# A change to a kernel

A Trainium2 kernel in raw Bass. Each change is traced through the code before it is run; then its result is given, and at the end why.

## The inputs

From the reference program:

~~~python
D_MODEL = 1024
BATCH = 1
SEQ = 1024
DEPTH = 1
DEC_BATCH = 1
DEC_SEQ = 512
PAST_LEN = 128
RWKV_HEAD = 64
RWKV_WIDTH = D_MODEL // 2
RWKV_HEADS = RWKV_WIDTH // RWKV_HEAD
DECAY_LORA = 64
ICLR_LORA = 64
GATE_LORA = 128
GN_EPS = 64e-5
MLA_HEADS = 8
QK_NOPE = 64
QK_ROPE = 32
V_HEAD = 64
Q_LORA = 768
KV_LORA = 256
ROPE_THETA = 10000.0
Q_BLOCK = 128
N_GROUPS = 4
EXPERTS_PER_GROUP = 8
N_EXPERTS = N_GROUPS * EXPERTS_PER_GROUP
TOP_K = 2
D_EXPERT = 256
MOE_BLOCK = 128
N_BRANCHES = 2
EPS = 1e-6
RWKV_COLS = 3 * RWKV_WIDTH + 2 * DECAY_LORA + 2 * ICLR_LORA + GATE_LORA
MLA_COLS = Q_LORA + KV_LORA + QK_ROPE
GATE_COLS = N_BRANCHES * D_MODEL
IN_COLS = RWKV_COLS + MLA_COLS + GATE_COLS
RWKV_SPLITS = (RWKV_WIDTH, 2 * RWKV_WIDTH, 3 * RWKV_WIDTH,
               3 * RWKV_WIDTH + DECAY_LORA, 3 * RWKV_WIDTH + 2 * DECAY_LORA,
               3 * RWKV_WIDTH + 2 * DECAY_LORA + ICLR_LORA,
               3 * RWKV_WIDTH + 2 * DECAY_LORA + 2 * ICLR_LORA)
~~~

The reference program's inputs, by name, type and shape:

~~~text
x_prompt: float32 [1, 1024, 1024]
x_sample: float32 [1, 512, 1024]
c_prompt: float32 [1, 1024]
c_sample: float32 [1, 1024]
w_ada: float32 [1, 1024, 6144]
b_ada: float32 [1, 6144]
norm1: float32 [1, 1024]
w_in: float32 [1, 1024, 5024]
shift_mu: float32 [1, 2, 1920]
decay_w0: float32 [1, 2, 512]
decay_up: float32 [1, 2, 64, 512]
iclr_a0: float32 [1, 2, 512]
iclr_up: float32 [1, 2, 64, 512]
gate_up: float32 [1, 128, 512]
k_k: float32 [1, 512]
k_a: float32 [1, 512]
r_k: float32 [1, 8, 64]
gn_w: float32 [1, 512]
gn_b: float32 [1, 512]
w_o_rwkv: float32 [1, 512, 1024]
q_a_norm: float32 [1, 768]
w_uq: float32 [1, 768, 768]
kv_a_norm: float32 [1, 256]
w_uk: float32 [1, 256, 512]
w_uv: float32 [1, 256, 512]
q_nope_norm: float32 [1, 64]
q_rope_norm: float32 [1, 32]
k_nope_norm: float32 [1, 64]
k_rope_norm: float32 [1, 32]
w_o_mla: float32 [1, 512, 1024]
b_merge: float32 [1, 2048]
w_out: float32 [1, 1024, 1024]
norm2: float32 [1, 1024]
w_rg: float32 [1, 1024, 4]
b_rg: float32 [1, 4]
w_re: float32 [1, 1024, 32]
b_re: float32 [1, 32]
w13: float32 [1, 32, 1024, 512]
w2: float32 [1, 32, 256, 1024]
~~~

## The kernel

This version passes the check below. Parts that the changes do not touch are left out, as marked.

~~~python
from contextlib import ExitStack
import numpy as np
import concourse.bass as bass
from concourse import mybir
ALU = mybir.AluOpType
ACT = mybir.ActivationFunctionType
AX = mybir.AxisListType
F32 = mybir.dt.float32
I32 = mybir.dt.int32
U32 = mybir.dt.uint32
F32R = mybir.dt.float32r
P = 128
# ... lines 13 to 15 left out
TOK = sum(SEQS)
TT = TOK // P
NB = 512
NT = TOK // NB
# ... lines 20 to 45 left out
class Scope:
# ... lines 47 to 53 left out
    def sb(self, name, shape, dt=F32):
        return self.ctx.enter_context(self.nc.sbuf_tensor(name, shape, dt))
    def ps(self, name, shape, dt=F32):
        return self.ctx.enter_context(self.nc.psum_tensor(name, shape, dt))
# ... lines 58 to 60 left out
def col(consts, name, k=0, n=None):
# ... lines 62 to 67 left out
def keep_busy(nc, consts, out, n):
    for _ in range(n):
        nc.tensor.matmul(out, consts["ident"][:], consts["p_end"][:].rearrange("p d f n -> p (d f n)"), start=True, stop=True)
# ... lines 71 to 81 left out
def modulation_and_norm(nc, dram, consts, h_hi, h_lo):
# ... lines 83 to 85 left out
    with ExitStack() as ctx:
# ... lines 87 to 138 left out
        def _(pool):
# ... lines 140 to 147 left out
            nc.gpsimd.tensor_tensor(first["low"][0][:], first["raw"][:, 0], first["high"][0][:].bitcast(F32), ALU.subtract).then_inc(first["split"][0], 1)
# ... lines 149 to 195 left out
        def _(act):
# ... lines 197 to 214 left out
            def high(t):
                act.wait_ge(m["h_act"], t + 1)
                act.wait_ge(m["h_dve"], t + 1)
                nc.scalar.copy(h_hi[:, :, toks(t)], h[:, t % 2]).then_inc(m["h_hi"], 1)
            def keep_parts(t):
# ... lines 220 to 222 left out
                nc.scalar.copy(parts[:, t % 2], ps_mod[:, t % 2]).then_inc(m["parts_kept"], 1)
# ... lines 224 to 240 left out
        def _(dve):
# ... lines 242 to 267 left out
            def low(t):
                dve.wait_ge(m["h_hi"], t + 1)
                V.tensor_tensor(h_lo[:, :, toks(t)], h[:, t % 2], h_hi[:, :, toks(t)].bitcast(F32), ALU.subtract).then_inc(m["h_lo"], 1)
# ... lines 271 to 300 left out
CH = 64
RF = 4
# ... lines 303 to 305 left out
def project_in_and_operands(nc, dram, consts, h_hi, h_lo):
    L, R = SEQS
    W = TOK + 1
    starts = (1, 513, L + 2)
    with ExitStack() as ctx:
# ... lines 311 to 337 left out
        ps = s.ps("ps_in", [P, 2, NT, NB])
# ... lines 339 to 402 left out
        def _(pool):
            def split(i, b):
# ... lines 405 to 409 left out
                nc.gpsimd.tensor_tensor(w_lo[b][:], w[:, b], w_hi[b][:].bitcast(F32), ALU.subtract).then_inc(w_split[b], 1)
# ... lines 411 to 415 left out
            def k_parts(t):
# ... lines 417 to 421 left out
                nc.gpsimd.tensor_tensor(k1[:], k, kka[:], ALU.subtract).then_inc(m["kd_parts"], 1)
# ... lines 423 to 443 left out
        def _(pe):
# ... lines 445 to 463 left out
            def spread_inverse(t):
                pe.wait_ge(m["inv_ready"], t + 1)
# ... lines 466 to 498 left out
        def _(act):
            def copy(i, b, n):
                c = 2 * i + b
                act.wait_ge(full[b][n], i + 1)
                if n == 0 and c >= 2:
                    act.wait_ge(mixed, c - 1)
                if shifted(c):
                    nc.scalar.copy(row[:, b, starts[n]:starts[n] + NB], ps[:, b, n]).then_inc(copied[b], 1)
                else:
                    g = c - N_SHIFTED
                    nc.scalar.activation(row[:, b, NB * n:NB * n + NB], ps[:, b, n], ACT.Tanh, bias=consts["half_merge"][:, g:g + 1], scale=0.5).then_inc(copied[b], 1)
            def store(c):
                act.wait_ge(mixed, c + 1)
                if shifted(c):
                    act.dma_start(dram["p_t"][c, :, 0:L], mix[:, 0:L]).then_inc(mix_stored, 16)
                    act.dma_start(dram["p_t"][c, :, L:TOK], mix[:, L + 1:W]).then_inc(mix_stored, 16)
# ... lines 515 to 558 left out
            for i in range(PAIRS):
# ... lines 560 to 568 left out
                copy(i, 0, 2)
                if t >= 0:
                    exponentials(t, 0)
                copy(i, 1, 0)
# ... lines 573 to 575 left out
                copy(i, 1, 1)
# ... lines 577 to 581 left out
                copy(i, 1, 2)
# ... lines 583 to 585 left out
        def _(dve):
            step = Chain(dve, own)
            prev, nxt = COLS["mu_prev"][0], COLS["mu_next"][0]
            def mix_rows(i, b):
# ... lines 590 to 593 left out
                if shifted(c):
                    step(nc.vector.tensor_scalar(mix[:], row[:, b, 1:1 + W], mu_c[:, c:c + 1], None, ALU.mult))
                    step(nc.vector.scalar_tensor_tensor(out=mix[:], in0=row[:, b, 0:W], scalar=consts["cols"][:, c + prev:c + prev + 1],
                                                        in1=mix[:], op0=ALU.mult, op1=ALU.add))
                    nc.vector.scalar_tensor_tensor(out=mix[:], in0=row[:, b, 2:2 + W], scalar=consts["cols"][:, c + nxt:c + nxt + 1],
# ... lines 599 to 601 left out
            def inverse_norm(t):
                dve.wait_ge(m["sqrt_ready"], t + 1)
                step(nc.vector.tensor_scalar(inv8[0:2 * RF], inv8[0:2 * RF], 1e-12, None, ALU.max))
                nc.vector.reciprocal(inv8[0:2 * RF], inv8[0:2 * RF]).then_inc(m["inv_ready"], 1)
# ... lines 606 to 611 left out
            def exponents(t, d):
# ... lines 613 to 617 left out
                if d == 0:
# ... lines 619 to 621 left out
                    step(nc.vector.tensor_tensor(chunked(e_in[d][:]), chunked(cum[:]), total, ALU.subtract))
                    nc.vector.tensor_tensor(e_ex[d][:], e_in[d][:], th_w[d][:], ALU.subtract).then_inc(m["e_ready"], 1)
                else:
                    step(nc.vector.tensor_tensor_scan(flat(e_ex[d]), reset[:], flat(th_w[d]), 0.0, ALU.mult, ALU.add))
                    nc.vector.tensor_tensor(e_in[d][:], th_w[d][:], e_ex[d][:], ALU.subtract).then_inc(m["e_ready"], 1)
# ... lines 627 to 662 left out
HEADS = 8
BLK = 32
LEVELS = 5
def wkv_scan(nc, dram, consts):
    with ExitStack() as ctx:
        s = Scope(nc, ctx)
        H = HEADS
        N = TT
        RUNS = ((0, SEQS[0] // P), (SEQS[0] // P, TT))
        AR, BK, LB = 3, 3, 3
        mask = s.sb("tri_mask", [P, 2, 3, CH])
        lmask = s.sb("level_mask", [P, LEVELS, CH])
        ident32 = s.sb("ident_blocks", [P, BLK])
        blk = s.sb("block_selectors", [P, 4])
        ar = s.sb("wkv_alpha_rho", [P, AR, 2, RF, 4 * CH])
        bk = s.sb("wkv_beta_kappa", [P, BK, 2, RF, 4 * CH])
        v = s.sb("wkv_v", [P, 2, RF, P])
        uv = s.sb("wkv_uv", [P, 2, 2, 2, H, CH])
        bk_tok = s.sb("wkv_bk_tok", [P, 2, 4, RF, P])
        lbm = s.sb("wkv_lbm", [P, LB, 4, H, P])
        nt = s.sb("wkv_nt", [P, 2, 2 * H, CH])
# ... lines 684 to 690 stand in the diff
        pp = s.sb("wkv_p", [P, H, CH])
        s0 = s.sb("wkv_state_decayed", [P, 2, RF, CH])
        s1 = s.sb("wkv_state_decayed_twice", [P, 2, RF, CH])
# ... lines 694 to 704 stand in the diff
        ar_loaded = [s.sem(f"wkv_ar_loaded{b}") for b in range(AR)]
        bk_loaded = [s.sem(f"wkv_bk_loaded{b}") for b in range(BK)]
        v_loaded = s.sem("wkv_v_loaded")
        y_stored = [s.sem(f"wkv_y_stored{b}") for b in range(2)]
        block = ctx.enter_context(nc.Block())
        def where(i, d):
            first, end = RUNS[int(i >= RUNS[1][0])]
            return i if d == 0 else first + end - 1 - i
        def chunk(k, d):
            return k if d == 0 else 1 - k
        def half(g):
            return slice(64 * g, 64 * g + 64)
        def quad(c, b):
# ... lines 718 to 723 stand in the diff
            n, to = where(i + k, d), 1 - chunk(k, d)
            return consts["p_end"][:, d, f, 2 * n + to:2 * n + to + 1]
        heads = [(g, f) for f in range(RF) for g in range(2)]
        RUN_ENDS = (RUNS[0][1], RUNS[1][1])
        @block.sync
        def _(sp):
# ... lines 730 to 732 left out
            sp.dma_start(blk[:], dram["block_selectors"][:, :]).then_inc(m["consts_in"], 16)
            def load_ar(i):
                if i >= AR:
                    sp.wait_ge(m["start_full"], 2 * (i - AR) + 2)
                for d in range(2):
                    sp.dma_start(ar[:, i % AR, d], dram["wkv_in"][d, where(i, d), :, 0]).then_inc(ar_loaded[i % AR], 16)
            def load_bk(i):
                if i >= BK:
                    sp.wait_ge(m["bk_turned"], 2 * (i - BK) + 2)
                for d in range(2):
                    sp.dma_start(bk[:, i % BK, d], dram["wkv_in"][d, where(i, d), :, 1]).then_inc(bk_loaded[i % BK], 16)
# ... lines 744 to 750 left out
            def store(i, k):
                sp.wait_ge(m["y_kept"], 2 * i + k + 1)
                for d in range(2):
                    c = chunk(k, d)
                    sp.dma_start(dram["wkv_y"][d, where(i, d), half(c)], y[half(1 - c), k]).then_inc(y_stored[k], 16)
# ... lines 756 to 776 left out
        def _(pe):
            ident = consts["ident"][:]
            def products(i, d, c):
                n = 2 * d + c
                if n == 0:
                    pe.wait_ge(ar_loaded[i % AR], 32 * (i // AR) + 32)
                    pe.wait_ge(bk_loaded[i % BK], 32 * (i // BK) + 32)
                    if i >= 1:
                        pe.wait_ge(m["v_kept"], i)
                else:
# ... lines 787 to 793 stand in the diff
                pe.wait_ge(v_loaded, 64 * i + 64)
                if i >= 1:
                    pe.wait_ge(m["mv_kept"], 2 * i)
                else:
                    pe.wait_ge(m["lbm_ready"], 4)
                for d in range(2):
                    for f in range(RF):
                        mm = nc.tensor.transpose(G[:, d, P * f:P * f + P], v[:, d, f], ident)
                mm.then_inc(m["v_turned"], 1)
            def turn_bk(i, d):
# ... lines 804 to 809 left out
                for c in range(2):
                    for f in range(RF):
                        mm = nc.tensor.transpose(G[:, c, P * f:P * f + P], bk[:, i % BK, d, f, pair(c)], ident)
                mm.then_inc(m["bk_turned"], 1)
            def mask_v(i, k):
                if k == 0:
                    pe.wait_ge(m["bk_kept"], 2 * i + 2)
                    pe.wait_ge(m["v_kept"], i + 1)
                else:
                    pe.wait_ge(m["mv_kept"], 2 * i + 1)
                for g, f in heads:
# ... lines 821 to 843 stand in the diff
                for h in range(H):
# ... lines 845 to 860 stand in the diff
                pe.wait_ge(m["y_kept"], 2 * i + k)
                for n, (f, d) in enumerate((f, d) for f in range(RF) for d in range(2)):
                    c = chunk(k, d)
                    for g in range(2):
                        mm = nc.tensor.matmul(Q[:, g, d, CH * f:CH * f + CH], ar[half(g), i % AR, d, f, pair(c)], s0[half(g), c, f],
                                              start=(n == 0), stop=True, skip_group_check=True)
                mm.then_inc(m["start_full"], 1)
            def from_values(i, k):
                pe.wait_ge(m["inv_ready"], i + 1)
                pe.wait_ge(m["p_ready"], 2 * i + k + 1)
# ... lines 871 to 877 stand in the diff
                for f in range(RF):
                    for d in range(2):
                        c = chunk(k, d)
                        for g in range(2):
                            mm = nc.tensor.matmul(S[half(g), c, CH * f:CH * f + CH], bk_tok[:, i % 2, 2 * d + c, f, half(g)], uv[:, i % 2, c, d, 2 * f + g],
                                                  start=True, stop=True)
                mm.then_inc(m["s_full"], 1)
            def update_output(i, k):
# ... lines 886 to 892 stand in the diff
                if j < 0:
# ... lines 894 to 903 stand in the diff
                if inner:
                    idle(j, 24)
                    level_z(j + 1, 1)
                    dense(j)
                    idle(j, 3)
                if seq:
                    from_state(j, 0)
                    fill(j, 3)
                if inner:
                    level_xz(j + 1, 1)
                    dense(j)
                    idle(j, 3)
# ... lines 916 to 918 left out
                if inner:
                    turn_v(j + 1)
                    level_z(j + 1, 2)
                    idle(j, 3)
# ... lines 923 to 929 left out
                if inner:
                    level_xz(j + 1, 2)
                    dense(j)
                    idle(j, 3)
# ... lines 934 to 940 left out
                if inner:
                    level_z(j + 1, 3)
                    dense(j)
                    idle(j, 3)
# ... lines 945 to 949 left out
                if inner:
                    level_xz(j + 1, 3)
                    idle(j, 3)
                if seq:
                    update_state(j, 1)
                if inner:
# ... lines 956 to 958 left out
                    idle(j, 3)
                if seq:
                    update_output(j, 1)
                if inner:
# ... lines 963 to 965 left out
                    idle(j, 3)
# ... lines 967 to 969 left out
                    idle(j, 3)
                    mask_v(j + 1, 1)
                    cross_product(j + 1)
            fill(N - 1, 10)
        @block.scalar
        def _(act):
# ... lines 976 to 983 stand in the diff
                    act.wait_ge(m["y_full"], 2 * (i - 2) + 2)
                for c in range(2):
                    ins = nc.scalar.copy(uv[half(1 - c), i % 2, c].rearrange("p d h t -> p d (h t)"), G[half(1 - c)])
                ins.then_inc(m["v_kept"], 1)
            def keep_bk(i, d):
                act.wait_ge(m["bk_turned"], 2 * i + d + 1)
                if i >= 2:
                    act.wait_ge(m["s_full"], 2 * (i - 2) + 2)
                nc.scalar.copy(bk_tok[:, i % 2, 2 * d:2 * d + 2].rearrange("p c f t -> p c (f t)"), G[:]).then_inc(m["bk_kept"], 1)
            def keep_u(i, k):
                act.wait_ge(m["u_full"], 2 * i + k + 1)
                for d in range(2):
                    c = chunk(k, d)
                    ins = nc.scalar.mul(uv[half(c), i % 2, c, d], W[half(c)], -1.0)
                ins.then_inc(m["u_kept"], 1)
            def decay_again(i, k):
# ... lines 1000 to 1002 left out
                for d in range(2):
                    c = chunk(k, d)
                    for f in range(RF):
                        ins = nc.scalar.mul(s1[:, 1 - c, f], s0[:, c, f], decay(i, k, d, f))
                ins.then_inc(m["s1_ready"], 1)
            def keep_nt(i):
                act.wait_ge(m["lbm_ready"], 4 * i + 4)
                if i >= 2:
                    act.wait_ge(m["half_full"], i - 1)
                    act.wait_ge(m["lev_ready"], LEVELS * (i - 1))
                for c in range(2):
                    ins = nc.scalar.copy(nt[half(c), i % 2].rearrange("p (d h) t -> p d h t", d=2),
                                         lbm[half(c), i % LB].rearrange("p (d c) h t -> p d c h t", d=2)[:, :, c, :, CH * c:CH * c + CH])
                ins.then_inc(m["nt_ready"], 1)
            def keep_mv(i, k):
                act.wait_ge(m["mv_full"], 2 * i + k + 1)
                if i >= 1:
                    act.wait_ge(m["y_kept"], 2 * (i - 1) + k + 1)
# ... lines 1021 to 1046 stand in the diff
                    keep_mv(j + 1, 0)
                    keep_half(j + 1)
                    keep_mv(j + 1, 1)
        @block.gpsimd
        def _(pool):
            pool.wait_ge(m["consts_in"], 64)
            def level(i, l):
                if l == 0:
                    pool.wait_ge(m["nt_ready"], i + 1)
                    if i >= 1:
                        pool.wait_ge(m["xt_first"], i)
                elif i >= 1:
                    pool.wait_ge(m["z_full"], 4 * (i - 1) + l)
                nc.gpsimd.tensor_tensor(lev[:, l], nt[:, i % 2], lmask[:, l].unsqueeze(1).to_broadcast([P, 2 * H, CH]), ALU.mult).then_inc(m["lev_ready"], 1)
            def first_inverse(i):
                pool.wait_ge(m["lev_ready"], LEVELS * i + 1)
# ... lines 1063 to 1065 left out
                nc.gpsimd.tensor_tensor(xt[:, i % 2], ident32[:].unsqueeze(1).to_broadcast([P, 2 * H, BLK]), lev[:, 0, :, 0:BLK], ALU.subtract).then_inc(m["x1_part"], 1)
                pool.wait_ge(m["x1_part"], i + 1)
                nc.gpsimd.tensor_tensor(xt[:, i % 2], xt[:, i % 2], lev[:, 0, :, BLK:CH], ALU.subtract).then_inc(m["xt_first"], 1)
            def spread_blocks(i):
                pool.wait_ge(m["x_ready"], LEVELS * i + LEVELS)
                pool.wait_ge(m["u_full"], 2 * i)
                nc.gpsimd.tensor_scalar(inv[:, :, 0:BLK], xt[:, i % 2], blk[:, 0:1], None, ALU.mult)
                nc.gpsimd.tensor_scalar(inv[:, :, BLK:CH], xt[:, i % 2], blk[:, 1:2], None, ALU.mult).then_inc(m["inv_parts"], 1)
# ... lines 1074 to 1084 left out
        def _(dve):
            dve.wait_ge(m["consts_in"], 64)
            def mask_products(i, d, c):
                n = 2 * d + c
                dve.wait_ge(m["products"], 4 * i + n + 1)
                if i >= LB:
                    dve.wait_ge(m["y_full"], 2 * (i - LB) + 2)
                nc.vector.tensor_tensor(lbm[:, i % LB, n].rearrange("p h (a t) -> p h a t", a=2), G[:].rearrange("p b (f a t) -> p (b f) a t", f=RF, a=2),
                                        mask[:, d, c:c + 2].unsqueeze(1).to_broadcast([P, H, 2, CH]), ALU.mult).then_inc(m["lbm_ready"], 1)
            def turned(dst, src):
                flat = lambda a: a.rearrange("p h t -> p (h t)")
                return nc.vector.transpose(flat(dst), flat(src))
            def first_turn(i):
                dve.wait_ge(m["xt_first"], i + 1)
                if i >= 2:
                    dve.wait_ge(m["half_full"], i - 1)
# ... lines 1101 to 1107 stand in the diff
            def whole_inverse(i):
                dve.wait_ge(m["cross_full"], i + 1)
# ... lines 1110 to 1116 stand in the diff
                dve.wait_ge(m["mv_kept"], 2 * i + k + 1)
                dve.wait_ge(m["u_full"], 2 * i + k)
                for d in range(2):
                    c = chunk(k, d)
                    ins = nc.vector.tensor_tensor(pp[half(c)].rearrange("p (g f) t -> p g (f t)", g=2), Q[half(c), :, d],
                                                  mv[half(c), k, 1 - c].rearrange("p (g x) -> p g x", g=2), ALU.add)
                ins.then_inc(m["p_ready"], 1)
            def add_y(i, k):
# ... lines 1125 to 1127 left out
                for d in range(2):
                    c = 1 - chunk(k, d)
                    ins = nc.vector.tensor_tensor(y[half(c), k].rearrange("p (f g t) -> p g f t", f=RF, g=2), Q[half(c), :, d].rearrange("p g (f t) -> p g f t", f=RF),
                                                  mv[half(c), k, c].rearrange("p (g f t) -> p g f t", g=2, f=RF), ALU.add)
# ... lines 1132 to 1183 left out
NOPE, ROPE = 64, 32
# ... lines 1185 to 1192 left out
def mla_project(nc, dram, consts):
    with ExitStack() as ctx:
# ... lines 1195 to 1226 left out
        ps_q = s.ps("ps_q", [P, 2, 512])
        ps_kv = s.ps("ps_kv", [P, 2, 512])
        ps_st = s.ps("ps_stats", [P, 512])
        ps_kpe = s.ps("ps_k_pe_turned", [P, ROPE])
        ps_t = s.ps("ps_heads_turned", [HD, 2, 512])
# ... lines 1232 to 1364 left out
        def _(act):
# ... lines 1366 to 1370 left out
            def high_latents(t):
                if t >= 2:
                    act.wait_ge(m["kv_full"], t - 1)
                nc.scalar.copy(lat_hi[:, t % 2], latent(t)).then_inc(m["lat_high"], 1)
# ... lines 1375 to 1377 left out
            def keep_q(t):
# ... lines 1379 to 1385 left out
                nc.scalar.mul(two(raw[:, t % 2, 0:QW]), ps_q[:, :, 0:HQ], rstd_l[:, t % 2, 0:1]).then_inc(m["q_kept"], 1)
            def keep_kpe(t):
                act.wait_ge(m["kpe_turned"], t + 1)
                nc.scalar.activation(sq_kpe[:], ps_kpe[:], ACT.Square, accum_out=ss[:, t % 2, 3 * HEADS:3 * HEADS + 1])
                nc.scalar.copy(raw_kpe[:, t % 2], ps_kpe[:]).then_inc(m["kpe_kept"], 1)
            def keep_kv(t):
                act.wait_ge(m["kv_full"], t + 1)
                nc.scalar.activation(sq[:, QW:QW + 512], ps_kv[:, 0], ACT.Square, scale=rstd_l[:, t % 2, 1:2])
                nc.scalar.mul(raw[:, t % 2, QW:QW + 512], ps_kv[:, 0], rstd_l[:, t % 2, 1:2]).then_inc(m["k_kept"], 1)
                act.wait_ge(v_stored[t % 2], 16 * (t // 2))
                nc.scalar.mul(v_out[:, t % 2], ps_kv[:, 1], rstd_l[:, t % 2, 1:2]).then_inc(m["v_kept"], 1)
# ... lines 1397 to 1399 left out
            def keep_turned(t):
                for g in (0, 2):
# ... lines 1402 to 1404 left out
                    nc.scalar.mul(outq[:, t % 2, 4 * g:4 * g + 4].rearrange("d u t -> d (u t)"), ps_t[:, 0], gain[0:HD, g // 2:g // 2 + 1]).then_inc(m["out_act"], 1)
            high_latents(0)
            square_latents(0)
            for k in range(QF):
                act.wait_ge(wq_loaded[k], 16)
                nc.scalar.mul(wq[0][:, k], wq_raw[:, k], col(consts, "qa_norm", k, 1)).then_inc(m["wq_high"], 1)
            latent_root(0)
            for k in range(KVF):
                act.wait_ge(wk_loaded[k], 32)
                nc.scalar.mul(wk[0][:, k], wk_raw[:, k], col(consts, "kva_norm", k, 1)).then_inc(m["wk_high"], 1)
# ... lines 1415 to 1438 left out
        def _(pool):
            def rope_heads(t):
# ... lines 1441 to 1445 left out
                half = ROPE // 2
                for i, (first, n, sem) in enumerate(((0, HEADS, m["turning_q"]), (HEADS, 1, m["turning_k"]))):
# ... lines 1448 to 1451 left out
                    nc.gpsimd.tensor_tensor(b[:, :, half:ROPE], x[:, :, 0:half], sin[:, :, half:ROPE], ALU.mult).then_inc(sem, 1)
# ... lines 1453 to 1462 left out
        def _(dve):
            def low_latents(t):
# ... lines 1465 to 1467 left out
                nc.vector.tensor_tensor(lat_lo[:, t % 2], latent(t), lat_hi[:, t % 2].bitcast(F32), ALU.subtract).then_inc(m["lat_low"], 1)
# ... lines 1469 to 1533 left out
            for k in range(QF):
                dve.wait_ge(m["wq_high"], k + 1)
                nc.vector.scalar_tensor_tensor(out=wq[1][:, k], in0=wq_raw[:, k], scalar=col(consts, "qa_norm", k, 1), in1=wq[0][:, k].bitcast(F32),
                                               op0=ALU.mult, op1=ALU.subtract).then_inc(m["wq_low"], 1)
            latent_var(0)
            for k in range(KVF):
                dve.wait_ge(m["wk_high"], k + 1)
                nc.vector.scalar_tensor_tensor(out=wk[1][:, k], in0=wk_raw[:, k], scalar=col(consts, "kva_norm", k, 1), in1=wk[0][:, k].bitcast(F32),
                                               op0=ALU.mult, op1=ALU.subtract).then_inc(m["wk_low"], 1)
# ... lines 1543 to 1571 left out
def attention(nc, dram, consts, om_t):
    with ExitStack() as ctx:
        s = Scope(nc, ctx)
        QT, RAW = 2, ATT_RAW
# ... lines 1576 to 1583 left out
        inv = s.sb("att_inverse", [P, 2, QT])
# ... lines 1585 to 1600 left out
        N, G = len(units), len(groups)
# ... lines 1602 to 1611 left out
        K, Q = 0, 1
        parts = [(0, h, kind, at) for h in range(2) for kind, at in ((K, half_0), (Q, half_0), (K, half_1))]
        split_at, needed = {}, {}
        for pair in range(PAIRS):
# ... lines 1616 to 1629 left out
        def _(sp):
            def load(i):
                pair, h, kind, at = parts[i]
                if i >= RAW:
                    sp.wait_ge(m["low"], i - RAW + 1)
                sp.dma_start(raw[:, i % RAW], dram["qk_t"][2 * pair + h + (HEADS if kind == K else 0), :, at]).then_inc(raw_in[i % RAW], 16)
            def load_v(pair):
                sp.dma_start(v[:, :, P * pair:P * pair + P], dram["v_mla"][:, :, P * pair:P * pair + P].rearrange("t p v -> p t v")).then_inc(v_loaded[pair], 16)
# ... lines 1638 to 1645 left out
        def _(pe):
            def scores(n):
                g, js, h = units[n]
                pair, t0, t, nk = groups[g]
# ... lines 1650 to 1674 left out
            def values(g, i):
                pair, t0, t, nk = groups[g]
                if g % len(rows) == 0 and i == 0:
                    pe.wait_ge(v_loaded[pair], 16)
# ... lines 1679 to 1701 left out
        def _(act):
            def split_high(i):
                pair, h, kind, at = parts[i]
                act.wait_ge(raw_in[i % RAW], 16 * (i // RAW) + 16)
                if pair > 0:
                    used = U0 // 2 if kind == Q and at == half_0 else UP if at == last else U0
                    act.wait_ge(m["s_full"], UP * (pair - 1) + used)
                nc.scalar.copy((k_hi, q_hi)[kind][:, h, at], raw[:, i % RAW]).then_inc(m["high"], 1)
            def exponentials(n):
                g, js, h = units[n]
                act.wait_ge(m["max_ready"], n + 1)
                if n >= 2:
                    act.wait_ge(m["t_full"], n - 1)
                    act.wait_ge(m["inv_ready"], n - 1)
# ... lines 1716 to 1723 left out
            def keep_turned(n):
# ... lines 1725 to 1729 left out
                nc.scalar.copy(prob_t[:, g % 2, h, 0:4, P * j:P * j + P], ps_t[:, 0].rearrange("p (c x) -> p c x", x=P)).then_inc(m["t_copied_act"], 1)
            def keep_spread(g):
# ... lines 1732 to 1734 left out
                nc.scalar.copy(spread[:, g % 2], ps_o[:, g % 2, 1]).then_inc(m["spread_kept"], 1)
# ... lines 1736 to 1748 left out
        def _(dve):
            def split_low(i):
                pair, h, kind, at = parts[i]
                dve.wait_ge(m["high"], i + 1)
                nc.vector.tensor_tensor((k_lo, q_lo)[kind][:, h, at], raw[:, i % RAW], (k_hi, q_hi)[kind][:, h, at].bitcast(F32),
                                        ALU.subtract).then_inc(m["low"], 1)
# ... lines 1755 to 1771 left out
            def inverse(n):
                js = units[n][1]
                dve.wait_ge(m["p_ready"], n + 1)
                nc.vector.reciprocal(inv[:, n % 2, 0:len(js)], total[:, n % 2, 0:len(js)]).then_inc(m["inv_ready"], 1)
            def widen(n):
                g, js, h = units[n]
                dve.wait_ge(m["inv_ready"], n + 1)
# ... lines 1779 to 1783 left out
            def keep_output(g):
                pair, t0, t, nk = groups[g]
                dve.wait_ge(m["spread_kept"], g + 1)
                nc.vector.tensor_tensor(om_t[:, pair, P * t:P * t + P * QT], ps_o[:, g % 2, 0], spread[:, g % 2], ALU.mult).then_inc(m["o_ready"], 1)
# ... lines 1788 to 1802 left out
EXPERTS, GROUPS, PER_GROUP = 32, 4, 8
ROUTER = GROUPS + EXPERTS
def finish_and_merge(nc, dram, consts, om_t, merged):
    with ExitStack() as ctx:
# ... lines 1807 to 1824 left out
        ps = s.ps("ps_branch", [P, 2, NB])
# ... lines 1826 to 1834 left out
        half = NT * DF
# ... lines 1836 to 1845 left out
        def _(sp):
# ... lines 1847 to 1851 left out
            def load_gate(u):
                a, df, n = units[u]
                if u >= GB:
# ... lines 1855 to 1857 left out
                    else:
                        sp.wait_ge(m["added"], v - half + 1)
# ... lines 1860 to 1961 left out
        def _(act):
            def om_high(n):
                nc.scalar.copy(src_hi[:, :, cols(n)], om_t[:, :, cols(n)]).then_inc(m["om_hi"], 1)
            def oa_high(n):
                act.wait_ge(m["oa"], (n + 1) * NB // PB)
                act.wait_ge(m["full"], half - NT + n + 1)
                nc.scalar.copy(src_hi[:, :, cols(n)], om_t[:, :, cols(n)]).then_inc(m["oa_hi"], 1)
            def w_high(w):
# ... lines 1970 to 1972 left out
                nc.scalar.copy(w_hi[:, w % 2], w_raw[:, w % RB]).then_inc(m["w_hi"], 1)
# ... lines 1974 to 1996 left out
        def _(dve):
            def om_low(n):
                dve.wait_ge(m["om_hi"], n + 1)
                nc.vector.tensor_tensor(src_lo[:, :, cols(n)], om_t[:, :, cols(n)], src_hi[:, :, cols(n)].bitcast(F32), ALU.subtract).then_inc(m["om_lo"], 1)
            def oa_low(n):
                dve.wait_ge(m["oa_hi"], n + 1)
                nc.vector.tensor_tensor(src_lo[:, :, cols(n)], om_t[:, :, cols(n)], src_hi[:, :, cols(n)].bitcast(F32), ALU.subtract).then_inc(m["oa_lo"], 1)
            def w_low(w):
                dve.wait_ge(m["w_hi"], w + 1)
                nc.vector.tensor_tensor(w_lo[:, w % 2], w_raw[:, w % RB], w_hi[:, w % 2].bitcast(F32), ALU.subtract).then_inc(m["w_lo"], 1)
            def gate_unit(u):
# ... lines 2008 to 2010 left out
                if a == 1:
                    nc.vector.tensor_tensor(merged[:, df, cols(n)], ps[:, u % 2], gate[:, u % GB], ALU.mult).then_inc(m["gated"], 1)
                else:
                    nc.vector.tensor_tensor(gate[:, u % GB], ps[:, u % 2], gate[:, u % GB], ALU.mult).then_inc(m["gated"], 1)
# ... lines 2015 to 2092 left out
    at, out = 0, {}
# ... lines 2094 to 2104 left out
def output_and_router(nc, dram, consts, merged, logits):
    G, E, T = GROUPS, EXPERTS, TT
    own = consts["routes"]
    with ExitStack() as ctx:
# ... lines 2109 to 2121 left out
        before, not_before = s.sb("before_high", [P, P], F32R), s.sb("not_before_high", [P, P], F32R)
# ... lines 2123 to 2130 left out
        ps = [s.ps(f"ps_out{b}", [P, 2, 512]) for b in range(2)]
# ... lines 2132 to 2197 left out
        def _(pe):
# ... lines 2199 to 2202 left out
            def half(t, n):
                for k in range(DF):
                    mm = part(t, n, k)
                return mm
# ... lines 2207 to 2242 left out
            for t in range(2, TT):
# ... lines 2244 to 2253 left out
                half(t, 1).then_inc(m["full"], 1)
# ... lines 2255 to 2267 left out
        def _(act):
            def stage_high(t):
                if t >= 2:
                    act.wait_ge(m["full"], t - 1)
                nc.scalar.copy(stage_hi[:, t % 2], tile(t)).then_inc(m["hi_ready"], 1)
            def copy_turned(t):
# ... lines 2274 to 2278 left out
                nc.scalar.copy(h2_t[:].rearrange("p (a k) t -> p a (k t)", a=2), ps_t[:]).then_inc(m["t_copied"], 1)
            stage_high(0)
            stage_high(1)
            for k in range(DF):
                act.wait_ge(w_loaded[k % 4], 16 * (k // 4) + 16)
                nc.scalar.copy(w_hi[:, k], w_now[:, k % 4]).then_inc(m["w_hi_ready"], 1)
# ... lines 2285 to 2300 left out
        def _(dve):
            def stage_low(t):
                dve.wait_ge(m["hi_ready"], t + 1)
                nc.vector.tensor_tensor(stage_lo[:, t % 2], tile(t), stage_hi[:, t % 2].bitcast(F32), ALU.subtract).then_inc(m["staged"], 1)
# ... lines 2305 to 2346 left out
            for k in range(DF):
                dve.wait_ge(m["w_hi_ready"], k + 1)
                nc.vector.tensor_tensor(w_lo[:, k], w_now[:, k % 4], w_hi[:, k].bitcast(F32), ALU.subtract).then_inc(m["w_split"], 1)
# ... lines 2350 to 2355 left out
            do(V.tensor_copy(before[:], table("before")))
            do(V.tensor_scalar(not_before[:], table("before"), -1.0, 1.0, ALU.mult, ALU.add))
# ... lines 2358 to 2398 left out
D_EXPERT = 256
# ... lines 2400 to 2411 left out
def route_and_experts(nc, dram, consts, merged, logits, weight):
    with ExitStack() as ctx:
        s = Scope(nc, ctx)
        G, E, T, F2, HK = GROUPS, EXPERTS, TT, D_EXPERT // P, DF // 2
        KT = TOP * T
# ... lines 2417 to 2453 left out
        shift, full, row, blk = (view(n, KT) for n in ("shift", "full", "row", "blk"))
# ... lines 2455 to 2457 left out
        xt = s.sb("xb_turned", [P, DF, P])
# ... lines 2459 to 2463 left out
        pair = lambda n: [s.sem(f"moe_{n}{b}") for b in range(2)]
# ... lines 2465 to 2471 left out
        def slot(t, b):
            if not isinstance(t, int):
                t = STATIC - 2 + b
            return (t - 1) % SLOTS if t > 0 else SLOTS
# ... lines 2476 to 2491 left out
        def _(sp):
            def load_w13(t, b, h, e, first=False):
# ... lines 2494 to 2502 left out
                sp.dma_start(at[:, ks(h)], src).then_inc(w13_in[slot(t, b)][h], 16)
# ... lines 2504 to 2594 left out
        def _(pe):
            def keep_busy(n):
                for _ in range(n):
                    nc.tensor.matmul(ps_xy[0][:, 0, 0:NTABLES], consts["ident"][:], consts["tables"][:], start=True, stop=True)
# ... lines 2599 to 2617 left out
            def into_hidden(t, b):
# ... lines 2619 to 2625 left out
                for h in range(2):
                    if plain:
                        pe.wait_ge(w13_in[slot(t, b)][h], slot_turn(t, b))
# ... lines 2629 to 2675 left out
        def _(act):
            nc.scalar.activation(g_exp, g_exp, ACT.Exp).then_inc(m["g_exp"], 1)
            nc.scalar.activation(ratio, ratio, ACT.Exp).then_inc(m["ratio"], 1)
            def rows_high(t, b):
# ... lines 2680 to 2686 left out
                nc.scalar.copy(out, ps_xy[b][:]).then_inc(m["x_hi"], 1)
            def weights_high(t, b, h):
                act.wait_ge(w13_in[slot(t, b)][h], slot_turn(t, b))
# ... lines 2690 to 2694 left out
                nc.scalar.copy(w_hi[:, ks(h)], w13_at[slot(t, b)][:, ks(h)]).then_inc(m["w_hi"], 1)
# ... lines 2696 to 2862 left out
def encoder(nc, dram):
    with ExitStack() as ctx:
        s = Scope(nc, ctx)
        consts = {
            "cols": s.sb("cols", [P, NCOLS]),
            "ident": s.sb("ident", [P, P]),
            "ones": s.sb("ones", [P, P]),
            "mod": s.sb("mod", [P, 6, 2, DF]),
            "scale1": s.sb("scale1", [P, 2, DF]),
# ... lines 2872 to 2876 left out
        with ExitStack() as inner:
            hs = Scope(nc, inner)
# ... lines 2879 to 2918 left out
def _tiles(w, width):
    K, M = w.shape
# ... lines 2921 to 2951 left out
def more_layouts(out, one):
# ... lines 2953 to 2974 left out
    inv = np.float32(1.0) / (np.float32(10000.0) ** (np.arange(0, ROPE, 2, dtype=np.float32) / np.float32(ROPE)))
# ... lines 2976 to 3009 left out
~~~

## The check

Each version is built for the chip and then run in the instruction-level simulator with its race detector on. The run must end, and the outputs must be finite and agree with the reference within bounds. A version can fail by a data race, a semaphore race, a deadlock, NaN or inf, wrong values, a read of memory that it has not written, or a refusal by the build. The simulator fills memory that was never written with NaN and refuses most reads of bytes that still belong to an earlier tile. The race detector takes semaphore waits and drains, with what follows from them, as order. Queue order serves between TensorE's matmuls and transposes, except in the row-tile case below; on another engine it does not order a compute instruction's write after an earlier compute instruction's read, whatever the distance. It also counts as data races, when nothing orders them, two engines on one PSUM bank and 32-partition quadrant, reads included; two matmuls from different row tiles of one tiling mode into one bank and quadrant; and two Pool instructions in which different Q7 cores both read or both write the same 16 partitions, the cores being counted from each operand's start partition. A wait on an engine's compute instruction covers its earlier compute instructions. Most reads of SBUF or PSUM bytes last written under another tensor's name are refused, padding included.

## Change 1, to the kernel above

~~~diff
--- before.py
+++ after.py
@@ -684,7 +684,8 @@
         lev = s.sb("wkv_levels", [P, LEVELS, 2 * H, CH])
         x = s.sb("wkv_x", [P, 2, 2 * H, BLK])
         xt = s.sb("wkv_xt", [P, 2, 2 * H, BLK])
-        z = s.sb("wkv_z", [P, 2 * H, CH])
+        z = s.sb("wkv_z", [P, 2, H, CH])
+        xt_over = s.sb("wkv_xt_over", [P, H, BLK])
         half_inv = s.sb("wkv_half_inverse", [P, 2 * H, BLK])
         inv = s.sb("wkv_inverse", [P, 2 * H, CH])
         mv = s.sb("wkv_mv", [P, 2, 2, H * CH])
@@ -694,11 +695,12 @@
         y = s.sb("wkv_y_tile", [P, 2, H * CH])
         Q = s.ps("ps_wkv_q", [P, 2, 2, RF * CH])
         W = s.ps("ps_wkv_w", [P, H, CH])
+        crossed = W[:].rearrange("p h t -> p (h t)").rearrange("p (d h t) -> p d h t", d=2, t=BLK)
         S = s.ps("ps_wkv_s", [P, 2, RF * CH])
-        LV = s.ps("ps_wkv_levels", [P, 2, 2 * H, BLK])
+        LV = s.ps("ps_wkv_levels", [P, 2, 2, H, BLK])
         G = s.ps("ps_wkv_g", [P, 2, 512])
         names = ("consts_in", "v_turned", "v_kept", "bk_turned", "bk_kept", "products", "lbm_ready", "nt_ready",
-                 "mv_full", "mv_kept", "lev_ready", "x_ready", "xt_ready", "x1_part", "xt_first",
+                 "mv_full", "mv_kept", "lev_ready", "x_ready", "xt_ready", "xt_over", "x1_part", "xt_first",
                  "z_full", "z_kept", "xz_full", "half_full", "half_kept", "cross_full", "inv_parts", "inv_ready",
                  "start_full", "p_ready", "u_full", "u_kept", "s_full", "y_full", "y_kept", "s1_ready", "s0_ready")
         m = {n: s.sem("wkv_" + n) for n in names}
@@ -718,6 +720,11 @@
             return slice(64 * c + 32 * b, 64 * c + 32 * b + 32)
         def hh(g, f):
             return g * RF + f
+        def slot(c, g, f):
+            return (g ^ c) * RF + f
+        def by_side(a):
+            return a.rearrange("p (d b f) t -> p d b (f t)", d=2, b=2)
+        level_tiles = [(d, f, c, b) for d in range(2) for f in range(RF) for c, b in ((0, 0), (1, 1), (0, 1), (1, 0))]
         def pair(c):
             return slice(2 * CH * c, 2 * CH * c + 2 * CH)
         def decay(i, k, d, f):
@@ -787,7 +794,7 @@
                     pe.wait_ge(m["lbm_ready"], 4 * i + n)
                 for f in range(RF):
                     for g in range(2):
-                        mm = nc.tensor.matmul(G[:, g, P * f:P * f + P], bk[half(g), i % BK, d, f, pair(c)], ar[half(g), i % AR, d, f, pair(c)],
+                        mm = nc.tensor.matmul(G[:, g ^ c, P * f:P * f + P], bk[half(g), i % BK, d, f, pair(c)], ar[half(g), i % AR, d, f, pair(c)],
                                               start=True, stop=True)
                 mm.then_inc(m["products"], 1)
             def turn_v(i):
@@ -821,23 +828,24 @@
                     for d in range(2):
                         c = chunk(k, d)
                         r = 1 - c
-                        mm = nc.tensor.matmul(G[:, r, CH * hh(g, f):CH * hh(g, f) + CH], lbm[half(r), i % LB, 2 * d + c, hh(g, f)],
+                        mm = nc.tensor.matmul(G[:, r, CH * hh(g, f):CH * hh(g, f) + CH], lbm[half(r), i % LB, 2 * d + c, slot(c, g, f)],
                                               uv[half(r), i % 2, c, d, 2 * f + g], start=True, stop=True)
                 mm.then_inc(m["mv_full"], 1)
             def level_z(i, l):
                 pe.wait_ge(m["lev_ready"], LEVELS * i + l + 1)
                 pe.wait_ge(m["x_ready"], LEVELS * i + l)
-                for h in range(2 * H):
-                    for c in range(2):
-                        mm = nc.tensor.matmul(LV[half(c), 0, h], lev[half(c), l, h], x[half(c), i % 2, h], start=True, stop=True)
+                for d, f, c, b in level_tiles:
+                    h = H * d + RF * b + f
+                    mm = nc.tensor.matmul(LV[half(b), c, 0, RF * d + f], lev[half(c), l, h], x[half(c), i % 2, h], start=True, stop=True)
                 mm.then_inc(m["z_full"], 1)
             def level_xz(i, l):
                 pe.wait_ge(m["z_kept"], 4 * i + l)
                 if l == 1 and i >= 1:
                     pe.wait_ge(m["inv_ready"], i)
-                for h in range(2 * H):
-                    for c in range(2):
-                        mm = nc.tensor.matmul(LV[half(c), 1, h], z[half(c), h], xt[half(c), i % 2, h], start=True, stop=True)
+                pe.wait_ge(m["xt_over"], 4 * i + l)
+                for d, f, c, b in level_tiles:
+                    right = xt[half(c), i % 2, H * d + RF * b + f] if b == c else xt_over[half(b), RF * d + f]
+                    mm = nc.tensor.matmul(LV[half(c), b, 1, RF * d + f], z[half(b), c, RF * d + f], right, start=True, stop=True)
                 mm.then_inc(m["xz_full"], 1)
             def half_product(i):
                 pe.wait_ge(m["x_ready"], LEVELS * i + LEVELS)
@@ -845,16 +853,18 @@
                     for d in range(2):
                         for c in range(2):
                             a, b = quad(c, d), quad(c, 1 - d)
-                            mm = nc.tensor.matmul(LV[b, 0, H * d + h], nt[a, i % 2, H * d + h, BLK * (1 - d):BLK * (1 - d) + BLK], x[a, i % 2, H * d + h],
+                            mm = nc.tensor.matmul(LV[b, d, 1, h], nt[a, i % 2, H * d + h, BLK * (1 - d):BLK * (1 - d) + BLK], x[a, i % 2, H * d + h],
                                                   start=True, stop=True)
                 mm.then_inc(m["half_full"], 1)
             def cross_product(i):
                 pe.wait_ge(m["half_kept"], i + 1)
+                if i >= 1:
+                    pe.wait_ge(m["u_kept"], 2 * i)
                 for h in range(H):
                     for d in range(2):
                         for c in range(2):
                             a, b = quad(c, d), quad(c, 1 - d)
-                            mm = nc.tensor.matmul(LV[a, 1, H * d + h], half_inv[b, H * d + h], xt[b, i % 2, H * d + h], start=True, stop=True)
+                            mm = nc.tensor.matmul(crossed[a, d, h], half_inv[b, H * d + h], xt[b, i % 2, H * d + h], start=True, stop=True)
                 mm.then_inc(m["cross_full"], 1)
             def from_state(i, k):
                 pe.wait_ge(m["s0_ready"], 2 * i + k + 1)
@@ -871,7 +881,7 @@
                 for g, f in heads:
                     for d in range(2):
                         c = chunk(k, d)
-                        mm = nc.tensor.matmul(W[half(c), 2 * f + g], inv[half(c), H * d + hh(g, f)], pp[half(c), hh(g, f)], start=True, stop=True)
+                        mm = nc.tensor.matmul(W[half(c), 2 * f + g], inv[half(c), H * d + slot(c, g, f)], pp[half(c), hh(g, f)], start=True, stop=True)
                 mm.then_inc(m["u_full"], 1)
             def update_state(i, k):
                 pe.wait_ge(m["u_kept"], 2 * i + k + 1)
@@ -886,7 +896,7 @@
                 for g, f in heads:
                     for d in range(2):
                         c = chunk(k, d)
-                        mm = nc.tensor.matmul(Q[half(1 - c), g, d, CH * f:CH * f + CH], lbm[half(c), i % LB, 2 * d + c, hh(g, f), CH - CH * c:2 * CH - CH * c],
+                        mm = nc.tensor.matmul(Q[half(1 - c), g, d, CH * f:CH * f + CH], lbm[half(c), i % LB, 2 * d + c, slot(c, g, f), CH - CH * c:2 * CH - CH * c],
                                               uv[half(c), i % 2, c, d, 2 * f + g], start=False, stop=True, skip_group_check=True)
                 mm.then_inc(m["y_full"], 1)
             def idle(j, n):
@@ -894,10 +904,11 @@
                     keep_busy(nc, consts, W[:].rearrange("p h t -> p (h t)")[:, 0:2 * RF * TOK // CH], n)
             def dense(j):
                 if j == N - 2:
+                    pe.wait_ge(m["inv_ready"], j + 1)
                     keep_busy(nc, consts, W[:].rearrange("p h t -> p (h t)")[:, 0:2 * RF * TOK // CH], 2)
             def fill(j, n):
                 if j == N - 1:
-                    keep_busy(nc, consts, LV[:, 0].rearrange("p h t -> p (h t)")[:, 0:2 * RF * TOK // CH], n)
+                    keep_busy(nc, consts, LV[:, 0, 0].rearrange("p h t -> p (h t)")[:, 0:2 * RF * TOK // CH], n)
             idle(-2, 20)
             for j in range(-2, N):
                 seq, inner, ahead = j >= 0, 0 <= j + 1 < N, j + 2 < N
@@ -976,8 +987,18 @@
             act.wait_ge(m["consts_in"], 64)
             def keep_z(i, l):
                 act.wait_ge(m["z_full"], 4 * i + l)
-                nc.scalar.mul(z[:, :, 0:BLK], LV[:, 0], blk[:, 0:1])
-                nc.scalar.mul(z[:, :, BLK:CH], LV[:, 0], blk[:, 1:2]).then_inc(m["z_kept"], 1)
+                nc.scalar.mul(z[:, :, :, 0:BLK], LV[:, :, 0], blk[:, 0:1])
+                nc.scalar.mul(z[:, :, :, BLK:CH], LV[:, :, 0], blk[:, 1:2]).then_inc(m["z_kept"], 1)
+            def copy_over(i, l):
+                if l == 1:
+                    act.wait_ge(m["xt_first"], i + 1)
+                else:
+                    act.wait_ge(m["xt_ready"], 4 * i + l - 1)
+                if i >= 1 or l >= 2:
+                    act.wait_ge(m["xz_full"], 4 * i + l - 1)
+                for b in range(2):
+                    ins = nc.scalar.copy(xt_over[half(b)].rearrange("p (d f) t -> p d (f t)", d=2), by_side(xt[half(1 - b), i % 2])[:, :, b])
+                ins.then_inc(m["xt_over"], 1)
             def keep_v(i):
                 act.wait_ge(m["v_turned"], i + 1)
                 if i >= 2:
@@ -1021,26 +1042,30 @@
                 nc.scalar.copy(mv[:, k], G[:]).then_inc(m["mv_kept"], 1)
             def keep_half(i):
                 act.wait_ge(m["half_full"], i + 1)
-                nc.scalar.copy(half_inv[:], LV[:, 0]).then_inc(m["half_kept"], 1)
+                nc.scalar.copy(half_inv[:].rearrange("p (d h) t -> p d h t", d=2), LV[:, :, 1]).then_inc(m["half_kept"], 1)
             for j in range(-2, N):
                 seq, inner, ahead = j >= 0, 0 <= j + 1 < N, j + 2 < N
                 if inner:
+                    copy_over(j + 1, 1)
                     keep_z(j + 1, 1)
                 if seq:
                     decay_again(j, 0)
                     keep_u(j, 0)
                 if inner:
+                    copy_over(j + 1, 2)
                     keep_v(j + 1)
                     keep_z(j + 1, 2)
                 if seq:
                     decay_again(j, 1)
                 if inner:
+                    copy_over(j + 1, 3)
                     keep_z(j + 1, 3)
                 if seq:
                     keep_u(j, 1)
                 if ahead:
                     keep_nt(j + 2)
                 if inner:
+                    copy_over(j + 1, 4)
                     keep_bk(j + 1, 0)
                     keep_z(j + 1, 4)
                     keep_bk(j + 1, 1)
@@ -1101,7 +1126,7 @@
                 turned(x[:, i % 2], xt[:, i % 2]).then_inc(m["x_ready"], 1)
             def next_inverse(i, l):
                 dve.wait_ge(m["xz_full"], 4 * i + l)
-                nc.vector.tensor_tensor(xt[:, i % 2], xt[:, i % 2], LV[:, 1], ALU.subtract).then_inc(m["xt_ready"], 1)
+                nc.vector.tensor_tensor(by_side(xt[:, i % 2]), by_side(xt[:, i % 2]), LV[:, :, 1].rearrange("p b (d f) t -> p d b (f t)", d=2), ALU.subtract).then_inc(m["xt_ready"], 1)
             def next_turn(i, l):
                 dve.wait_ge(m["xt_ready"], 4 * i + l)
                 turned(x[:, i % 2], xt[:, i % 2]).then_inc(m["x_ready"], 1)
@@ -1110,7 +1135,7 @@
                 dve.wait_ge(m["inv_parts"], i + 1)
                 for d, (at, sign) in enumerate(((slice(BLK, CH), blk[:, 2:3]), (slice(0, BLK), blk[:, 3:4]))):
                     hs = slice(H * d, H * d + H)
-                    ins = nc.vector.scalar_tensor_tensor(out=inv[:, hs, at], in0=LV[:, 1, hs], scalar=sign, in1=inv[:, hs, at], op0=ALU.mult, op1=ALU.add)
+                    ins = nc.vector.scalar_tensor_tensor(out=inv[:, hs, at], in0=crossed[:, d], scalar=sign, in1=inv[:, hs, at], op0=ALU.mult, op1=ALU.add)
                 ins.then_inc(m["inv_ready"], 1)
             def add_p(i, k):
                 dve.wait_ge(m["start_full"], 2 * i + k + 1)
~~~

### Trace

1. The hunks, in order.
- `z` becomes [P, 2, H, CH], same bytes; new SBUF `xt_over` [P, H, BLK], 1 KiB a partition.
- `crossed` is a view of `W`'s bank; `LV` becomes [P, 2, 2, H, BLK]; new semaphore `xt_over`.
- New helpers `slot`, `by_side`, `level_tiles`.
- `products` writes `G[:, g ^ c]`; `mask_v`, `from_values`, `update_output` index `lbm` or `inv` by `slot(c, g, f)`.
- `level_z`, `level_xz`, `half_product` write new places in `LV`; `cross_product` writes `crossed` and waits on `u_kept`.
- `dense` waits on `inv_ready`; `fill` writes `LV[:, 0, 0]`.
- ScalarE: `keep_z`, `keep_half` re-indexed, new `copy_over`.
- VectorE: `next_inverse` reads `LV[:, :, 1]`, `whole_inverse` reads `crossed`.

2. Geometry. `LV` is 2·2·8·32·4 = 4096 B, two banks; index 1 now picks the bank, index 2 the 1 KiB half within it. Both stages therefore share both banks. `W` is 8·64·4 = 2048 B, one bank; `crossed` is 2·8·32 = 512 columns, exact. `fill` slices 2·4·TOK/64 columns; with TOK = 1024 + 512 = 1536 that is 192, inside the 256 of `LV[:, 0, 0]`. N = 12.

3. Head order. `products` puts head (g, f) of chunk c in `lbm` position (g^c)·4 + f, which is `slot(c, g, f)`. `keep_nt` copies `lbm[half(c)]` for chunk c, so `nt`, `lev`, `xt`, `x`, `inv` on half c carry the same order. `from_values` reads `inv` by `slot` and `pp` by `hh`; `pp` comes from `Q[half(c), :, d]` and `mv`, both still written by `hh`. `mask_v` and `update_output` read `lbm[..., 2*d+c, slot(c, g, f)]`. The row tiles of `products`, g = 0 and 1, still land in different banks for either c. Consistent.

4. Values of the level step. Tile (c, b) has h = 8d + 4b + f. `level_z` puts its 64×32 result on partitions half(b), bank c, slot 4d + f. `keep_z` spreads it into `z[half(b), c, 4d+f]`; `blk` masks by partition, and the old code applied it to both halves alike in the role of position within a half, so moving a result between halves keeps its 32-block. `level_xz` takes `z[half(b), c, ...]` as stationary and needs `xt[half(c), h]` on partitions half(b). For b == c it is there. For b ≠ c, `copy_over` writes `xt_over[half(b)]` (d, f) from `xt[half(1-b)]` side b, that is h = 8d + 4b + f with c = 1 − b. Output `LV[half(c), b, 1, 4d+f]`; `next_inverse` pairs `by_side(xt)` [p, d, b, (f t)] with `LV[:, :, 1]` rearranged to the same order. The match is exact. The copy moves 64 partitions between starts 64 and 0, each given through dim 0 as the Trainium skill (SBUF — State Buffer) requires; whether ScalarE allows differing starts the Trainium skill does not say.

5. Row tiles into one bank. `level_z`: row half c writes bank c only. `level_xz`: row half b writes bank b only. Does `level_xz` (row b, bank b, half c) collide with the earlier `level_z` (row c, bank c)? Bank b is written by row b in both. `half_product`: row quad(c, d), output quad(c, 1−d) in bank d; each bank and quadrant has one row tile. `cross_product`: output quadrant quad(c, d) always from row quad(c, 1−d), one to one, so one bank is enough. `start=True` clears bits only, and none of these accumulates.

6. ScalarE and VectorE on the shared `LV` banks. `keep_z(i, l)` → `z_kept` → `level_xz(i, l)` → `xz_full` → `next_inverse(i, l)`. Then `xt_ready` → `next_turn` → `x_ready` = 5i + l + 1, which `level_z(i, l+1)` waits for; `keep_z(i, l+1)` waits on `z_full`. For i = 0, l = 1: `x_ready` 2 gates `level_z(0, 2)`. `half_product(i)` waits `x_ready` 5i + 5, after `next_inverse(i, 4)`. Closed within an iteration.

7. Across iterations: can `level_z(i+1, 1)` write both banks while `keep_half(i)` reads them? `cross_product(i)` waits `half_kept >= i + 1` and precedes it on TensorE. Closed. `fill(11, …)` comes after `cross_product(11)` by the same wait, and `whole_inverse` no longer reads `LV`.

8. `cross_product(i)` into `W`. Earlier reader: `keep_u(i-1, 1)`, raising `u_kept` to 2(i−1) + 2 = 2i; the new wait matches (i = 1: 2; i = 11: 22). It is also issued before in ScalarE's loop, so no cycle. For i = 0, `idle(-1, 3)` wrote `W` earlier on TensorE with full-row matmuls, another tiling mode, in queue order; `idle` acts only for j < 0, so none follows `cross_product(0)`.

9. `whole_inverse(i)` reading `W`. Next writer `from_values(i, 0)` waits `inv_ready >= i + 1`. `keep_u(i, 0)` follows `u_full`. `dense(10)` first: waits `inv_ready >= 11`, covering `whole_inverse(10)`, which needs `cross_product(10)` from iteration 9 and `inv_parts`; `level_xz(11, 1)` already waits `inv_ready >= 11`. Do later `dense(10)` calls meet `keep_u(10, k)`? The printed ones follow `level_xz(11, 1)`, `level_xz(11, 2)`, `level_z(11, 3)`. ScalarE runs `keep_z(11,1)`, `keep_u(10,0)`, `keep_z(11,2)`, so `z_kept` 46 covers `keep_u(10, 0)` before the third call, provided `from_values(10, 0)` lies after the second; those lines are left out and unchanged.

10. `xt_over`. Writes: `copy_over(i, l)` raises the count to 4i + l; the reader waits 4i + l. Write after read: `xz_full >= 4i + l − 1` is the previous `level_xz` (i = 1, l = 1: 4; i = 11, l = 4: 47). First read at (0, 1) follows the first write, all 128 partitions and 8 slots.

11. `copy_over` reading `xt[i % 2]`. Producer: `xt_first` i + 1 for l = 1, `xt_ready` 4i + l − 1 otherwise. Next writer `next_inverse(i, l)` waits `xz_full` 4i + l, behind `xt_over`. `first_inverse(i+2)` follows `lev_ready`, `nt_ready` i + 3, and `keep_nt(i+2)` is issued on ScalarE after `copy_over(i, 4)`, so the wait covers it.

12. Cycles from the new ScalarE waits. `copy_over(j+1, 1)` needs `first_inverse(j+1)`, fed by `keep_nt(j+1)` from iteration j − 1; `level_z(j+1, 1)` needs it already. `copy_over(j+1, 2)` needs `next_inverse(j+1, 1)` and now precedes `keep_v`, whose `turn_v` is issued after `level_xz(j+1, 1)`. `copy_over(j+1, 4)` needs `next_inverse(j+1, 3)` and precedes `keep_bk`; `level_xz(j+1, 3)` is issued before `update_state(j, 1)` and needs only earlier ScalarE work. The VectorE order and the place of `turn_bk` are left out; the printed lines form no cycle.

13. Weighing. No printed line gives a fault. The riskiest new access is `cross_product` writing `W`'s bank between `keep_u` and `whole_inverse`; `pe.wait_ge(m["u_kept"], 2 * i)` closes it before, the `inv_ready` waits in `from_values` and `dense` after. Residual risk lies in the cross-half copy and the omitted orders. The version is expected to pass.

Verdict before the run: it passes the check (chance of passing: 77 in 100).

### Result

The version read memory that it had not written, or went out of bounds.

~~~text
RuntimeError: Attempt to read data for psum tensor ps_wkv_w (id: 10) accessed memory that's potentially conflicting with
  - ps_in (line 57, 
~~~

## Trying a fix

The message refuses a read of `ps_wkv_w` (id 10) over bytes of `ps_in`, whose allocation is at line 57. `cross_product` writes `crossed[a, d, h]` only on `a = quad(c, d)`: partitions 0-31 and 64-95 for d = 0, the other two quadrants for d = 1. `whole_inverse` reads `crossed[:, d]` on all 128. In the old `LV[:, 1]` the level products had already filled the rest. In `W`, `idle` fills at most 192 of 512 columns and `from_values(0, 0)` comes after `inv_ready`, so columns 192-255 of d = 0 and all 256 of d = 1 still hold foreign bytes on the unwritten quadrants. A zero sign does not prevent the read. The repair must read only the written quadrants; narrowing `whole_inverse` needs no filler write or wait. `keep_half` is safe: `level_xz` fills its whole region.

~~~diff
--- before.py
+++ after.py
@@ -1136,5 +1136,7 @@
                 for d, (at, sign) in enumerate(((slice(BLK, CH), blk[:, 2:3]), (slice(0, BLK), blk[:, 3:4]))):
                     hs = slice(H * d, H * d + H)
-                    ins = nc.vector.scalar_tensor_tensor(out=inv[:, hs, at], in0=crossed[:, d], scalar=sign, in1=inv[:, hs, at], op0=ALU.mult, op1=ALU.add)
+                    for c in range(2):
+                        a = quad(c, d)
+                        ins = nc.vector.scalar_tensor_tensor(out=inv[a, hs, at], in0=crossed[a, d], scalar=sign[a], in1=inv[a, hs, at], op0=ALU.mult, op1=ALU.add)
                 ins.then_inc(m["inv_ready"], 1)
             def add_p(i, k):
~~~

Each of the four VectorE instructions reads exactly one quadrant and one direction that `cross_product(i)` wrote. The skipped quadrants already hold their `spread_blocks` values and would receive zero, likely by the signs in `block_selectors`. Outputs are disjoint, all inputs start on the same partition, and the last instruction alone raises `inv_ready`, so counts stand. No space is added. Later arithmetic, the cross-half copy and the omitted engine orders remain the risk. Chance of passing: 85 in 100.

The patched version passed the check.

The pass confirms that the full-partition read was the fault. The patch cures it: `whole_inverse` now reads only what `cross_product` wrote. That the skipped quadrants lose nothing rests on `block_selectors`, whose values are not printed. "The repair must read only the written quadrants" is too strong: writing the rest of `W` first would also serve. The patch gives up two wide VectorE instructions for four narrow ones; it was not run on a chip.

## Why change 1 failed

The rule is the check's own: most reads of SBUF or PSUM bytes last written under another tensor's name are refused, this one included, even where a mask would discard the value. Before the change `level_xz` had filled `LV[:, 1, hs]` on both halves, so the full-partition read met no foreign bytes. On a chip, finite `ps_in` leftovers times a zero sign would do no harm, and only inf or NaN would (not run).

The trace in hindsight. Step 9, "`whole_inverse(i)` reading `W`", checked only the order against later writers and never asked who had written the bytes read. Step 2's "`crossed` is 2·8·32 = 512 columns, exact" is true but compared sizes only. The parts were already in the trace: step 5 noted "output quadrant quad(c, d)", step 8 noted "`idle(-1, 3)` wrote `W` earlier", and step 2 had computed the same slice width as 192. Setting the write `crossed[a, d, h]` against the read `crossed[:, d]` at i = 0 shows the gap from printed lines alone. Step 10 made this first-read test for `xt_over`, but no step made it for `crossed`. Step 13's "No printed line gives a fault" is therefore false. The patched version passed with the change's waits untouched, so the order argued in steps 8 and 9 was not at fault.

To carry over. When a change moves a result to another tensor and its reader takes more than the result's own writer writes, masked or not, list the partitions and columns written under the new name before the first trip's read. The old place may have been filled by another stage.
